# A change to a kernel

A Trainium2 kernel in Tile for eight cores. Each change is traced through the code before it is run; then its result is given, and at the end why.

## The inputs

From the reference program:

~~~python
D_MODEL = 1024
BATCH = 1
SEQ = 1024
DEPTH = 1
D_ATTN = D_MODEL // 2
HEAD_DIM_A = 64
N_HEADS_A = D_ATTN // HEAD_DIM_A
DILATED_BRANCHES = ((128, 1), (512, 4), (2048, 16))
BAND_BLOCK = 128
D_MLSTM = D_MODEL // 2
N_HEADS_M = 4
HEAD_DIM_M = D_MLSTM // N_HEADS_M
CONV_WIDTH = 4
MLSTM_CHUNK = 128
D_MIX = D_ATTN + D_MLSTM
PROJ_WIDTHS = (D_ATTN, D_ATTN, D_ATTN, D_MLSTM, D_MLSTM, D_MLSTM, N_HEADS_M, N_HEADS_M)
N_EXPERTS = 32
TOP_K = 4
D_EXPERT = D_MODEL
SWIGLU_LIMIT = 7.0
SWIGLU_ALPHA = 1.702
MOE_BLOCK = 128
DEEPNORM_ALPHA = (2 * DEPTH) ** 0.25
DEEPNORM_BETA = (8 * DEPTH) ** -0.25
LN_EPS = 1e-5
RMS_EPS = 1e-6
kernel_name = "hymba_dilated_mlstm_moe_deepnorm"
~~~

The reference program's inputs, by name, type and shape, before any split over the cores:

~~~text
x: bfloat16 [1, 1024, 1024]
w_in: bfloat16 [1, 1024, 3080]
conv_w: bfloat16 [1, 4, 512]
conv_b: bfloat16 [1, 512]
w_mq: bfloat16 [1, 4, 128, 128]
w_mk: bfloat16 [1, 4, 128, 128]
b_igate: bfloat16 [1, 4]
b_fgate: bfloat16 [1, 4]
mnorm_g: bfloat16 [1, 512]
w_out: bfloat16 [1, 1024, 1024]
ln1_g: bfloat16 [1, 1024]
ln1_b: bfloat16 [1, 1024]
w_router: bfloat16 [1, 1024, 32]
b_router: bfloat16 [1, 32]
w_gate: bfloat16 [1, 32, 1024, 1024]
b_gate: bfloat16 [1, 32, 1024]
w_up: bfloat16 [1, 32, 1024, 1024]
b_up: bfloat16 [1, 32, 1024]
w_down: bfloat16 [1, 32, 1024, 1024]
b_down: bfloat16 [1, 32, 1024]
ln2_g: bfloat16 [1, 1024]
ln2_b: bfloat16 [1, 1024]
~~~

## The kernel

This version passes the check below. Parts that the changes do not touch are left out, as marked.

~~~python
import numpy as np
import concourse.bass as bass
from concourse import mybir
BF = mybir.dt.bfloat16
F32 = mybir.dt.float32
U32 = mybir.dt.uint32
ALU = mybir.AluOpType
ACT = mybir.ActivationFunctionType
AX = mybir.AxisListType
ALPHA = 2.0 ** 0.25
NEG = -1.0e30
GROUPS = [list(range(8))]
def input_shard_spec():
    ab = ("core_a", "core_b")
    abh = ("core_a", "core_b", "hbm")
    return {
        "conv_w": (None, None, ab),
        "conv_b": (None, ab),
        "w_mq": (None, ab, None, None),
        "w_mk": (None, ab, None, None),
        "b_igate": (None, ab),
        "b_fgate": (None, ab),
        "w_gate": (None, abh, None, None),
        "b_gate": (None, abh, None),
        "w_up": (None, abh, None, None),
        "b_up": (None, abh, None),
        "w_down": (None, abh, None, None),
        "b_down": (None, abh, None),
    }
def _consts():
    p = np.arange(128)[:, None]
    f = np.arange(128)[None, :]
    z = np.zeros((128, 128), np.float32)
    causal_qk = np.where(f <= p, 0.0, NEG)
    prev_qk = np.where(f >= p, 0.0, NEG)
    blk_qk = np.where((f <= p) & (f // 64 == p // 64), 0.0, NEG)
    causal_kq = np.where(f >= p, 0.0, NEG)
    next_kq = np.where(p >= f, 0.0, NEG)
    blk_kq = np.where((f >= p) & (f // 64 == p // 64), 0.0, NEG)
    ident = np.eye(128)
    tri_strict = (p < f).astype(np.float32)
    ones = np.ones((128, 128))
    oneso = np.full((128, 128), 1.0 / 128)
    iota = np.broadcast_to(np.arange(256)[None, :], (128, 256))
    vals = np.zeros((128, 8, 2))
    vals[:, :, 0] = p
    vals[:, :, 1] = np.arange(8)[None, :]
    sel = np.zeros((128, 4, 128))
    for e in range(4):
        sel[e, e] = 1
    sel = sel.reshape(128, 512)
    bf = np.concatenate([prev_qk, causal_qk, blk_qk, causal_kq, next_kq, blk_kq, ident, tri_strict, ones, oneso,
                         iota, vals.reshape(128, 16), sel], 1).astype(np.float32)
    tri = (p <= f).astype(np.float32)
    dump = (1024 + np.arange(128))[:, None] + np.zeros((1, 8))
    f32 = np.concatenate([ident, tri, ones, causal_kq, dump], 1).astype(np.float32)
    return bf, f32
DBG = {}
DBGT = {}
def kernel(tc, ins, outs):
    nc = tc.nc
    cbf_np, cf_np = _consts()
    cbf_d = nc.inline_tensor(cbf_np.astype(mybir.dt.np(BF)), "cbf")
    cf_d = nc.inline_tensor(cf_np, "cf")
    hall = nc.dram_tensor("hall", [1024, 1024], BF)
    ypart = nc.dram_tensor("ypart", [1152, 1024], BF)
    out = outs[0]
    x = ins["x"]
    w_in = ins["w_in"]
    pid = nc.partition_id()
    hd = pid // 2
    def dump(name, ap):
        if name in DBGT:
            nc.sync.dma_start(out=DBGT[name][tuple(slice(None) for _ in DBGT[name].shape)], in_=ap)
    with tc.sbuf_pool(name="wpool", bufs=4) as wpool, tc.sbuf_pool(name="keep", bufs=1) as keep, \
            tc.psum_pool(name="ps", bufs=4) as psp:
        def ps(dt=F32, shape=None):
            return psp.tile(shape or [128, 1024], dt, name="ps", tag="ps")
        cb = keep.tile([128, cbf_np.shape[1]], BF, name="cb")
        cf = keep.tile([128, cf_np.shape[1]], F32, name="cf")
        m_prev_cur = cb[:, 0:256]
        m_cur = cb[:, 128:256]
        m_blk = cb[:, 256:384]
        mT_cur_next = cb[:, 384:640]
        mT_cur = cb[:, 384:512]
        mT_blk = cb[:, 640:768]
        idb = cb[:, 768:896]
        tri_s = cb[:, 896:1024]
        ones_b = cb[:, 1024:1152]
        ones_o = cb[:, 1152:1280]
        iota_c = cb[:, 1280:1536]
        vals = cb[:, 1536:1552].rearrange("p (r v) -> p r v", v=2)
        sel = cb[:, 1552:2064].rearrange("p (e f) -> p e f", e=4)
        idf = cf[:, 0:128]
        tri_f = cf[:, 128:256]
        ones_f = cf[:, 256:384]
        mTf = cf[:, 384:512]
        dumprow = cf[:, 512:520]
        xo = keep.tile([128, 1024], BF, name="xo")
        g1 = keep.tile([128, 1024], BF, name="g1")
        b1 = keep.tile([128, 1024], BF, name="b1")
        g2 = keep.tile([128, 1024], BF, name="g2")
        b2 = keep.tile([128, 1024], BF, name="b2")
        wr = keep.tile([128, 8, 32], BF, name="wr")
        brt = keep.tile([128, 32], BF, name="brt")
        bge = keep.tile([128, 4, 8], BF, name="bge")
        bue = keep.tile([128, 4, 8], BF, name="bue")
        bde = keep.tile([4, 1024], BF, name="bde")
        hres = keep.tile([128, 1024], F32, name="hres")
        mix = tc.sbuf_pool(name="mix", bufs=1)
        mx_ = mix.__enter__()
        b16 = tc.sbuf_pool(name="b16", bufs=2)
        b16p = b16.__enter__()
        b2c = tc.sbuf_pool(name="b2", bufs=16)
        b2p = b2c.__enter__()
        f4c = tc.sbuf_pool(name="f4", bufs=4)
        f4p = f4c.__enter__()
        def b2t(shape, name):
            return b2p.tile(shape, BF, name=name, tag="b2")
        def f4t(shape, name):
            return f4p.tile(shape, F32, name=name, tag="f4")
        xs = b16p.tile([128, 8, 1024], BF, name="xs", tag="b16")
        xT = b16p.tile([128, 8, 1024], BF, name="xT", tag="b16")
# ... lines 124 to 127 left out
        ws = mx_.tile([128, 8, 386], BF, name="ws")
        def wcol(c0, n, o):
            src = w_in[0, :, bass.ds(c0, n)].rearrange("(k p) c -> p k c", p=128)
            nc.sync.dma_start(out=ws[:, :, o:o + n], in_=src, allow_slow_non_contiguous=True)
# ... lines 132 to 139 left out
        cw = mx_.tile([128, 4], BF, name="cw")
        nc.sync.dma_start(out=cw[:], in_=ins["conv_w"][0].rearrange("w c -> c w"), allow_slow_non_contiguous=True)
        cbias = mx_.tile([128, 1], BF, name="cbias")
        nc.sync.dma_start(out=cbias[:], in_=ins["conv_b"][0].rearrange("(c o) -> c o", o=1), allow_slow_non_contiguous=True)
        wmqk = mx_.tile([128, 2, 128], BF, name="wmqk")
        nc.sync.dma_start(out=wmqk[:, 0, :], in_=ins["w_mq"][0, 0])
        nc.sync.dma_start(out=wmqk[:, 1, :], in_=ins["w_mk"][0, 0])
        big = mx_.tile([128, 2], BF, name="big")
        nc.sync.dma_start(out=big[:, 0:1], in_=ins["b_igate"][0].partition_broadcast(128), allow_slow_non_contiguous=True)
        nc.sync.dma_start(out=big[:, 1:2], in_=ins["b_fgate"][0].partition_broadcast(128), allow_slow_non_contiguous=True)
        wom = mx_.tile([128, 8, 512], BF, name="wom")
        nc.sync.dma_start(out=wom[:], in_=w_in[0, :, 2560:3072].rearrange("(k p) c -> p k c", p=128))
        mg = mx_.tile([128, 4], BF, name="mg")
        nc.sync.dma_start(out=mg[:], in_=ins["mnorm_g"][0].rearrange("(g p) -> p g", p=128), allow_slow_non_contiguous=True)
        nc.sync.dma_start(out=xo[:], in_=x[0, bass.ds(pid * 128, 128), :])
        for tl, nm in ((g1, "ln1_g"), (b1, "ln1_b"), (g2, "ln2_g"), (b2, "ln2_b")):
            nc.sync.dma_start(out=tl[:], in_=ins[nm][0].partition_broadcast(128))
        nc.sync.dma_start(out=wr[:], in_=ins["w_router"][0].rearrange("(k p) c -> p k c", p=128))
        nc.sync.dma_start(out=brt[:], in_=ins["b_router"][0].partition_broadcast(128))
        for tl, nm in ((bge, "b_gate"), (bue, "b_up")):
            nc.sync.dma_start(out=tl[:], in_=ins[nm][0].rearrange("e (k p) -> p e k", p=128), allow_slow_non_contiguous=True)
        nc.sync.dma_start(out=bde[:], in_=ins["b_down"][0])
        wts = {}
        def load_w(i, pool):
            e, nm = i // 3, ("w_gate", "w_up", "w_down")[i % 3]
            w = pool.tile([128, 8, 1024], BF, name="wt", tag="wt")
            for hf in range(2):
                nc.sync.dma_start(out=w[:, 4 * hf:4 * hf + 4, :],
                                  in_=ins[nm][0, e, 512 * hf:512 * hf + 512, :].rearrange("(k p) c -> p k c", p=128))
            wts[e, nm] = w
        zt = b2t([128, 1024], "zt")
        nc.gpsimd.memset(zt[:], 0.0)
        for t in range(8):
            nc.sync.dma_start(out=ypart[128 * t:128 * t + 128, :], in_=zt[:])
        for i in range(4):
            load_w(i, wpool)
        for t in range(8):
            p = ps(BF, [128, 8, 128])
            for d in range(8):
                nc.tensor.transpose(p[:, d, :], xs[:, t, 128 * d:128 * d + 128], idb)
            (nc.vector.tensor_copy if t % 2 else nc.scalar.copy)(xT[:, :, 128 * t:128 * t + 128], p[:])
        xTo = b2t([128, 8, 128], "xTo")
        nc.vector.tensor_copy(xTo[:], xT[:, :, bass.ds(pid * 128, 128)])
        def proj(o, n):
            p = ps()
            for h in range(2):
                for d in range(8):
                    nc.tensor.matmul(p[0:n, 512 * h:512 * h + 512], ws[:, d, o:o + n], xT[:, d, 512 * h:512 * h + 512],
                                     start=d == 0, stop=d == 7)
            return p
        p = proj(256, 128)
        xm = b2t([128, 1028], "xm")
        nc.vector.memset(xm[:, 0:4], 0.0)
        nc.vector.tensor_copy(xm[:, 4:1028], p[:])
        dg = mx_.tile([128, 4, 128], BF, name="dg")
        cwf = mx_.tile([128, 5], F32, name="cwf")
        nc.vector.tensor_copy(cwf[:, 0:4], cw[:])
        nc.vector.tensor_copy(cwf[:, 4:5], cbias[:])
        cbh = mx_.tile([128, 1], F32, name="cbh")
# ... lines 199 to 201 left out
        pg = ps(F32, [128, 8, 2])
# ... lines 203 to 205 left out
        gi = mx_.tile([128, 8], F32, name="gi")
        gf = mx_.tile([128, 8], F32, name="gf")
        bigf = mx_.tile([128, 2], F32, name="bigf")
# ... lines 209 to 231 left out
        wo = b16p.tile([128, 8, 1024], BF, name="wo", tag="b16")
# ... lines 233 to 238 left out
        va = mx_.tile([128, 3, 8, 128], BF, name="va")
# ... lines 240 to 256 left out
        mxs = mx_.tile([128, 24], BF, name="mxs")
        def s4(tl, r, b0, n):
            return tl[:, bass.ds(r + 512 * b0, n, step=4)]
        for g in range(2):
# ... lines 261 to 310 left out
        first = [True, True]
        def pv(cols, vt, pt, span):
            halves = span
            st = False
            for hh in halves:
                if first[hh]:
                    st = True
                    first[hh] = False
            nc.tensor.matmul(cols, vt, pt, start=st, stop=False, skip_group_check=True)
# ... lines 320 to 347 left out
        for cur, tot in groups:
# ... lines 349 to 355 left out
            pt = ptpool.tile([128, 1024], BF, name="pt")
# ... lines 357 to 392 left out
        lf = mx_.tile([128, 8], F32, name="lf")
        t1 = mx_.tile([128, 8], F32, name="t1")
# ... lines 395 to 402 left out
        G = mx_.tile([128, 8], F32, name="G")
        nc.vector.tensor_copy(G[:], pG[:])
        bj = mx_.tile([128, 8], F32, name="bj")
        nc.vector.tensor_tensor(bj[:], gi[:], G[:], ALU.subtract)
        pGb, pbb = ps(F32, [128, 8, 128]), ps(F32, [128, 8, 128])
        for src, pp in ((G, pGb), (bj, pbb)):
            for c in range(8):
                nc.tensor.matmul(pp[:, c, :], src[:, c:c + 1].to_broadcast([128, 128]), idf, start=c % 4 == 0, stop=c % 4 == 3, skip_group_check=True)
        zer = mx_.tile([128, 1], F32, name="zer")
        nc.gpsimd.memset(zer[:], 0.0)
        Bb = mx_.tile([128, 8, 128], F32, name="Bb")
        nc.vector.tensor_tensor_scan(Bb[:].rearrange("p c t -> p (c t)"), pbb[:].rearrange("p c t -> p (c t)"), zer[:].to_broadcast([128, 1024]), 0.0, ALU.max, ALU.max)
        negm = mx_.tile([64, 1024], F32, name="negm")
        nc.vector.scalar_tensor_tensor(negm[:], pGb[0:64].rearrange("p c t -> p (c t)"), -1.0, Bb[0:64].rearrange("p c t -> p (c t)"), ALU.mult, ALU.subtract)
        Bend = mx_.tile([128, 8], F32, name="Bend")
        nc.vector.tensor_copy(Bend[:], Bb[:, :, 127])
        wcol_ = mx_.tile([128, 8], F32, name="wcol_")
        nc.vector.tensor_tensor(wcol_[:], bj[:], Bend[:], ALU.subtract)
        nc.scalar.activation(wcol_[:], wcol_[:], ACT.Exp)
        dcol = mx_.tile([128, 8], F32, name="dcol")
        nc.vector.tensor_tensor(dcol[:, 1:8], Bend[:, 0:7], Bend[:, 1:8], ALU.subtract)
        nc.scalar.activation(dcol[:, 1:8], dcol[:, 1:8], ACT.Exp)
        X = f4t([128, 8, 128], "X")
        nc.vector.tensor_tensor(X[:], mTf.unsqueeze(1).to_broadcast([128, 8, 128]), Bb[:], ALU.subtract)
        E = b2t([128, 8, 128], "E")
# ... lines 428 to 437 left out
        PT = b2t([128, 8, 128], "PT")
# ... lines 439 to 444 left out
        C = f4t([128, 8, 128], "C")
# ... lines 446 to 455 left out
        snd = b2t([128, 1024], "snd")
# ... lines 457 to 461 left out
        dn = f4t([64, 1024], "dn")
# ... lines 463 to 473 left out
        tho = mx_.tile([128, 4, 128], F32, name="tho")
        nc.scalar.activation(tho[:], pm[:], ACT.Tanh, scale=0.5)
        mgf = mx_.tile([128, 4], F32, name="mgf")
# ... lines 477 to 482 left out
        with tc.collective(replica_groups=GROUPS, shared_outs=[rcv[:]], sems=1) as cc:
            inc = cc.remote_dma_broadcast_einops(rcv[:], snd[:].rearrange("p (s t) -> p s t", s=8), remote_sem=cc.sems[0],
                                                 rearrange="R p S t -> S p R t")
            cc.wait_inc(cc.sems[0], inc, acquire=[rcv[:]])
        epsr = mx_.tile([128, 1], F32, name="epsr")
        nc.vector.memset(epsr[:], 1e-6)
# ... lines 489 to 494 left out
        rs = mx_.tile([128, 4, 128], BF, name="rs")
# ... lines 496 to 504 left out
        py = ps()
# ... lines 506 to 508 left out
        epsl = keep.tile([128, 1], F32, name="epsl")
        nc.vector.memset(epsl[:], 1e-5)
        def layer_norm(z, gt, bt, dst):
            st = keep.tile([128, 2, 6], F32, name="lnst")
            for h in range(2):
                nc.vector.bn_stats(st[:, h, :], z[:, 512 * h:512 * h + 512])
            mv = keep.tile([128, 2], F32, name="lnmv")
            nc.vector.bn_aggr(mv[:], st[:].rearrange("p a b -> p (a b)"))
            rstd = keep.tile([128, 1], F32, name="lnr")
            nc.scalar.activation(rstd[:], mv[:, 1:2], ACT.Ln, bias=epsl[:])
            nc.scalar.activation(rstd[:], rstd[:], ACT.Exp, scale=-0.5)
            nc.vector.tensor_scalar(z[:], z[:], mv[:, 0:1], rstd[:], ALU.subtract, ALU.mult)
            nc.vector.tensor_tensor(z[:], z[:], gt[:], ALU.mult)
            nc.vector.tensor_tensor(dst, z[:], bt[:], ALU.add)
        nc.vector.scalar_tensor_tensor(hres[:], xo[:], ALPHA, py[:], ALU.mult, ALU.add)
        layer_norm(hres, g1, b1, hres[:])
        dump("h", hres[:])
        hb = b2t([128, 1024], "hb")
        nc.scalar.copy(hb[:], hres[:])
        pt_ = ps(F32, [128, 8, 128])
        for d in range(8):
            nc.tensor.transpose(pt_[:, d, :], hres[:, 128 * d:128 * d + 128], idf)
        hT = f4t([128, 8, 128], "hT")
        nc.vector.tensor_copy(hT[:, 0:4], pt_[:, 0:4])
        nc.scalar.copy(hT[:, 4:8], pt_[:, 4:8])
        wrf = mx_.tile([128, 8, 32], F32, name="wrf")
        nc.gpsimd.tensor_copy(wrf[:], wr[:])
        pl = ps(F32, [128, 32])
        for d in range(8):
            nc.tensor.matmul(pl[:], hT[:, d, :], wrf[:, d, :], start=d == 0, stop=d == 7)
        lg = mx_.tile([128, 32], F32, name="lg")
        nc.vector.tensor_tensor(lg[:], pl[:], brt[:], ALU.add)
        v8 = mx_.tile([128, 8], F32, name="v8")
        nc.vector.max(v8[:], lg[:])
        nm = mx_.tile([128, 1], F32, name="nm")
        nc.vector.tensor_scalar(nm[:], v8[:, 0:1], -1.0, None, ALU.mult)
        ex = mx_.tile([128, 32], F32, name="ex")
        nc.scalar.activation(ex[:], lg[:], ACT.Exp, bias=nm[:])
        gsum = mx_.tile([128, 1], F32, name="gsum")
        gts = mx_.tile([128, 32], F32, name="gts")
        nc.vector.scalar_tensor_tensor(gts[:], lg[:], v8[:, 3:4], ex[:], ALU.is_ge, ALU.mult, accum_out=gsum[:])
        nc.vector.reciprocal(gsum[:], gsum[:])
        nc.vector.tensor_scalar(gts[:], gts[:], gsum[:], None, ALU.mult)
        dump("gts", gts[:])
        gall = keep.tile([128, 8, 32], F32, name="gall")
        with tc.collective(replica_groups=GROUPS, shared_outs=[gall[:], hall[:, :]], sems=2) as cc:
            i1 = cc.remote_dma_broadcast_einops(gall[:], gts[:], remote_sem=cc.sems[0], repeat="R p c -> S p R c")
            i2 = cc.remote_dma_broadcast_einops(hall[:, :], hb[:], remote_sem=cc.sems[1], repeat="R p c -> S (R p) c")
            cc.wait_inc(cc.sems[0], i1, acquire=[gall[:]])
            cc.wait_inc(cc.sems[1], i2, acquire=[hall[:, :]])
        ptp.__exit__(None, None, None)
        f4c.__exit__(None, None, None)
        b2c.__exit__(None, None, None)
        b16.__exit__(None, None, None)
        mix.__exit__(None, None, None)
        with tc.sbuf_pool(name="w2", bufs=3) as w2, tc.sbuf_pool(name="moe", bufs=1) as mo, tc.sbuf_pool(name="moe2", bufs=2) as mo2:
            G4 = mo.tile([128, 8, 4], F32, name="G4")
            nc.vector.tensor_copy(G4[:], gall[:, :, bass.ds(pid * 4, 4)])
            M4 = mo.tile([128, 8, 4], BF, name="M4")
            nc.vector.tensor_scalar(M4[:], G4[:], 0.0, None, ALU.is_gt)
            pp = ps(F32, [128, 8, 4])
            nc.tensor.matmul(pp[:], tri_s, M4[:], start=True, stop=False, skip_group_check=True)
            for r in range(7):
                nc.tensor.matmul(pp[:, r + 1:8, :], ones_b, M4[:, r:r + 1, :].to_broadcast([128, 7 - r, 4]), start=False, stop=r == 6, skip_group_check=True)
            pos = mo.tile([128, 8, 4], F32, name="pos")
            nc.vector.scalar_tensor_tensor(pos[:], pp[:], 5000.0, M4[:], ALU.subtract, ALU.mult)
            nc.vector.tensor_scalar(pos[:], pos[:], 5000.0, None, ALU.add)
            V = mo.tile([128, 8, 4, 5], BF, name="V")
            nc.vector.memset(V[:], 1.0)
            nc.vector.tensor_copy(V[:, :, :, 0:2], vals.unsqueeze(2).to_broadcast([128, 8, 4, 2]))
            nc.vector.tensor_copy(V[:, :, :, 2], G4[:])
            gl = mo.tile([128, 8, 4], F32, name="gl")
            nc.vector.tensor_tensor(gl[:], G4[:], V[:, :, :, 2], ALU.subtract)
            nc.vector.tensor_copy(V[:, :, :, 3], gl[:])
            pidx = ps(F32, [128, 8, 5])
            gat = mo.tile([128, 8], F32, name="gat")
            ix = mo.tile([128, 8], U32, name="ix")
            ixs = mo.tile([128, 8], U32, name="ixs")
            sidx = mo.tile([128, 8, 5], F32, name="sidx")
            fidx = mo.tile([128, 8], F32, name="fidx")
            fs = mo.tile([128, 8], F32, name="fs")
            for e in range(4):
                S = mo2.tile([128, 8, 256], BF, name="S")
                for r in range(8):
                    nc.vector.tensor_scalar(S[:, r, :], iota_c, pos[:, r, e:e + 1], None, ALU.is_equal)
                for h in range(2):
                    for r in range(8):
                        nc.tensor.matmul(pidx[:, 2 * e + h, :], S[:, r, 128 * h:128 * h + 128], V[:, r, e, :], start=(r == 0 and e == 0 and h == 0), stop=r == 7, skip_group_check=True)
                sl = slice(2 * e, 2 * e + 2)
                nc.vector.tensor_copy(sidx[:, sl, :], pidx[:, sl, :])
                nc.vector.tensor_tensor(gat[:, sl], sidx[:, sl, 2], sidx[:, sl, 3], ALU.add)
                nc.vector.scalar_tensor_tensor(fidx[:, sl], sidx[:, sl, 1], 128.0, sidx[:, sl, 0], ALU.mult, ALU.add)
                nc.vector.tensor_copy(ix[:, sl], fidx[:, sl])
                nc.vector.tensor_tensor(fs[:, sl], fidx[:, sl], dumprow[:, sl], ALU.subtract)
                nc.vector.tensor_tensor(fs[:, sl], fs[:, sl], sidx[:, sl, 4], ALU.mult)
                nc.vector.tensor_tensor(fs[:, sl], fs[:, sl], dumprow[:, sl], ALU.add)
                nc.vector.tensor_copy(ixs[:, sl], fs[:, sl])
            dump("ix", ix[:])
            bgf = mo.tile([128, 4, 8], F32, name="bgf")
            buf_ = mo.tile([128, 4, 8], F32, name="buf_")
            nc.vector.tensor_copy(bgf[:], bge[:])
            nc.vector.tensor_scalar(buf_[:], bue[:], 1.0, None, ALU.add)
            def expert(e, h):
                k = 2 * e + h
                xg = mo2.tile([128, 1024], BF, name="xg")
                nc.gpsimd.indirect_dma_start(out=xg[:], out_offset=None, in_=hall[:, :],
                                             in_offset=bass.IndirectOffsetOnAxis(ap=ix[:, k:k + 1], axis=0))
                pt2 = ps(BF, [128, 8, 128])
                for d in range(8):
                    nc.tensor.transpose(pt2[:, d, :], xg[:, 128 * d:128 * d + 128], idb)
                xgT = mo2.tile([128, 8, 128], BF, name="xgT")
                nc.vector.tensor_copy(xgT[:, 0:4], pt2[:, 0:4])
                nc.scalar.copy(xgT[:, 4:8], pt2[:, 4:8])
                hd_ = mo2.tile([128, 8, 128], BF, name="hd_")
                for t in range(8):
                    p = ps(F32, [128, 2, 512])
                    for j, nm in enumerate(("w_gate", "w_up")):
                        for d in range(8):
                            nc.tensor.matmul(p[:, j, 0:128], wts[e, nm][:, d, 128 * t:128 * t + 128], xgT[:, d, :], start=d == 0, stop=d == 7)
                    g = mo2.tile([128, 128], F32, name="g_")
                    u = mo2.tile([128, 128], F32, name="u_")
                    s = mo2.tile([128, 128], F32, name="s_")
                    nc.vector.tensor_scalar(g[:], p[:, 0, 0:128], bgf[:, e, t:t + 1], 7.0, ALU.add, ALU.min)
                    nc.scalar.activation(s[:], g[:], ACT.Tanh, scale=0.851)
                    nc.vector.tensor_scalar(u[:], p[:, 1, 0:128], buf_[:, e, t:t + 1], 8.0, ALU.add, ALU.min)
                    nc.vector.scalar_tensor_tensor(s[:], s[:], 1.0, g[:], ALU.add, ALU.mult)
                    nc.vector.scalar_tensor_tensor(hd_[:, t, :], u[:], -6.0, s[:], ALU.max, ALU.mult)
                pd = ps()
                for hh in range(2):
                    o = pd[:, 512 * hh:512 * hh + 512]
                    nc.tensor.matmul(o, sel[0:4, e, :], bde2[:, 512 * hh:512 * hh + 512], start=True, stop=False)
                    for t in range(8):
                        nc.tensor.matmul(o, hd_[:, t, :], wts[e, "w_down"][:, t, 512 * hh:512 * hh + 512], start=False, stop=t == 7)
                ye = mo2.tile([128, 1024], BF, name="ye")
                nc.scalar.mul(ye[:], pd[:], gat2[:, k:k + 1])
                nc.gpsimd.indirect_dma_start(out=ypart[:, :], out_offset=bass.IndirectOffsetOnAxis(ap=ixs[:, k:k + 1], axis=0),
                                             in_=ye[:], in_offset=None, compute_op=ALU.add)
            bde2 = mo.tile([4, 1024], BF, name="bde2")
            nc.vector.tensor_scalar(bde2[:], bde[:], 2.0, None, ALU.mult)
            gat2 = mo.tile([128, 8], F32, name="gat2")
            nc.vector.tensor_scalar(gat2[:], gat[:], 0.5, None, ALU.mult)
            for i in range(4, 7):
                load_w(i, w2)
            for e in range(4):
                for h in range(2):
                    expert(e, h)
                for i in ((7, 8, 9), (10, 11), (), ())[e]:
                    load_w(i, w2 if i == 11 else wpool)
            ysum = mo.tile([128, 1024], BF, name="ysum")
            with tc.collective(replica_groups=GROUPS, shared_outs=[ysum[:]], shared_ins=[ypart[:, :]], sems=1) as cc:
                inc = cc.remote_dma_broadcast_einops(ysum[:], ypart[0:1024, :], remote_sem=cc.sems[0], reduce="R (S p) c -> S p c", op=ALU.add)
                cc.wait_inc(cc.sems[0], inc, acquire=[ysum[:]], acquire_for_writing=[ypart[:, :]])
            dump("ysum", ysum[:])
            z = mo.tile([128, 1024], F32, name="z")
            nc.vector.scalar_tensor_tensor(z[:], hres[:], ALPHA, ysum[:], ALU.mult, ALU.add)
            ob = mo.tile([128, 1024], BF, name="ob")
            layer_norm(z, g2, b2, ob[:])
            oall = mo.tile([128, 8, 1024], BF, name="oall")
            with tc.collective(replica_groups=GROUPS, shared_outs=[oall[:]], sems=1) as cc:
                inc = cc.remote_dma_broadcast_einops(oall[:], ob[:], remote_sem=cc.sems[0], repeat="R p c -> S p R c")
                cc.wait_inc(cc.sems[0], inc, acquire=[oall[:]])
            nc.sync.dma_start(out=out[0].rearrange("(r p) c -> p r c", p=128), in_=oall[:])
~~~

## The check

Each version is built for the chip and then run in the instruction-level simulator with its race detector on. The run must end, and the outputs must be finite and agree with the reference within bounds. A version can fail by a data race, a semaphore race, a deadlock, NaN or inf, wrong values, a read of memory that it has not written, or a refusal by the build. The simulator fills memory that was never written with NaN and refuses most reads of bytes that still belong to an earlier tile. Tile gives a tile its slot at its first write; tiles of one tag take their slots in the order in which the code first writes them, while other ready work may be reordered; a deadlock over slots is found when the kernel is built.

## Change 1, to the kernel above

~~~diff
--- before.py
+++ after.py
@@ -4,6 +4,8 @@
 BF = mybir.dt.bfloat16
 F32 = mybir.dt.float32
 U32 = mybir.dt.uint32
+I32 = mybir.dt.int32
+CAP = 256
 ALU = mybir.AluOpType
 ACT = mybir.ActivationFunctionType
 AX = mybir.AxisListType
@@ -41,28 +43,24 @@
     tri_strict = (p < f).astype(np.float32)
     ones = np.ones((128, 128))
     oneso = np.full((128, 128), 1.0 / 128)
-    iota = np.broadcast_to(np.arange(256)[None, :], (128, 256))
-    vals = np.zeros((128, 8, 2))
-    vals[:, :, 0] = p
-    vals[:, :, 1] = np.arange(8)[None, :]
-    sel = np.zeros((128, 4, 128))
-    for e in range(4):
-        sel[e, e] = 1
-    sel = sel.reshape(128, 512)
+    iota = np.broadcast_to(np.arange(1, 257)[None, :], (128, 256))
+    vals = np.ones((128, 8, 4, 5))
+    vals[:, :, :, 0] = p[:, :, None]
+    vals[:, :, :, 1] = 128 * np.arange(8)[None, :, None] - 1024
     bf = np.concatenate([prev_qk, causal_qk, blk_qk, causal_kq, next_kq, blk_kq, ident, tri_strict, ones, oneso,
-                         iota, vals.reshape(128, 16), sel], 1).astype(np.float32)
+                         iota, vals.reshape(128, 160)], 1).astype(np.float32)
     tri = (p <= f).astype(np.float32)
-    dump = (1024 + np.arange(128))[:, None] + np.zeros((1, 8))
+    dump = np.concatenate([1024 + p, -p], 1)
     f32 = np.concatenate([ident, tri, ones, causal_kq, dump], 1).astype(np.float32)
     return bf, f32
-DBG = {}
+DBG = {'snd':([128,1024],BF),'h':([128,1024],F32),'gts':([128,32],F32),'ysum':([128,1024],BF)}
 DBGT = {}
 def kernel(tc, ins, outs):
     nc = tc.nc
     cbf_np, cf_np = _consts()
     cbf_d = nc.inline_tensor(cbf_np.astype(mybir.dt.np(BF)), "cbf")
     cf_d = nc.inline_tensor(cf_np, "cf")
-    hall = nc.dram_tensor("hall", [1024, 1024], BF)
+    hall = nc.dram_tensor("hall", [1152, 1024], BF)
     ypart = nc.dram_tensor("ypart", [1152, 1024], BF)
     out = outs[0]
     x = ins["x"]
@@ -73,7 +71,9 @@
         if name in DBGT:
             nc.sync.dma_start(out=DBGT[name][tuple(slice(None) for _ in DBGT[name].shape)], in_=ap)
     with tc.sbuf_pool(name="wpool", bufs=4) as wpool, tc.sbuf_pool(name="keep", bufs=1) as keep, \
-            tc.psum_pool(name="ps", bufs=4) as psp:
+            tc.sbuf_pool(name="keep2", bufs=1) as keep2:
+        psc = tc.psum_pool(name="ps", bufs=4)
+        psp = psc.__enter__()
         def ps(dt=F32, shape=None):
             return psp.tile(shape or [128, 1024], dt, name="ps", tag="ps")
         cb = keep.tile([128, cbf_np.shape[1]], BF, name="cb")
@@ -89,13 +89,13 @@
         ones_b = cb[:, 1024:1152]
         ones_o = cb[:, 1152:1280]
         iota_c = cb[:, 1280:1536]
-        vals = cb[:, 1536:1552].rearrange("p (r v) -> p r v", v=2)
-        sel = cb[:, 1552:2064].rearrange("p (e f) -> p e f", e=4)
+        vals = cb[:, 1536:1696].rearrange("p (r e v) -> p r e v", e=4, v=5)
         idf = cf[:, 0:128]
         tri_f = cf[:, 128:256]
         ones_f = cf[:, 256:384]
         mTf = cf[:, 384:512]
-        dumprow = cf[:, 512:520]
+        slot_hi = cf[:, 512:513]
+        slot_neg = cf[:, 513:514]
         xo = keep.tile([128, 1024], BF, name="xo")
         g1 = keep.tile([128, 1024], BF, name="g1")
         b1 = keep.tile([128, 1024], BF, name="b1")
@@ -105,7 +105,7 @@
         brt = keep.tile([128, 32], BF, name="brt")
         bge = keep.tile([128, 4, 8], BF, name="bge")
         bue = keep.tile([128, 4, 8], BF, name="bue")
-        bde = keep.tile([4, 1024], BF, name="bde")
+        bde = keep.tile([128, 4, 8], BF, name="bde")
         hres = keep.tile([128, 1024], F32, name="hres")
         mix = tc.sbuf_pool(name="mix", bufs=1)
         mx_ = mix.__enter__()
@@ -156,9 +156,8 @@
             nc.sync.dma_start(out=tl[:], in_=ins[nm][0].partition_broadcast(128))
         nc.sync.dma_start(out=wr[:], in_=ins["w_router"][0].rearrange("(k p) c -> p k c", p=128))
         nc.sync.dma_start(out=brt[:], in_=ins["b_router"][0].partition_broadcast(128))
-        for tl, nm in ((bge, "b_gate"), (bue, "b_up")):
+        for tl, nm in ((bge, "b_gate"), (bue, "b_up"), (bde, "b_down")):
             nc.sync.dma_start(out=tl[:], in_=ins[nm][0].rearrange("e (k p) -> p e k", p=128), allow_slow_non_contiguous=True)
-        nc.sync.dma_start(out=bde[:], in_=ins["b_down"][0])
         wts = {}
         def load_w(i, pool):
             e, nm = i // 3, ("w_gate", "w_up", "w_down")[i % 3]
@@ -171,6 +170,7 @@
         nc.gpsimd.memset(zt[:], 0.0)
         for t in range(8):
             nc.sync.dma_start(out=ypart[128 * t:128 * t + 128, :], in_=zt[:])
+        nc.sync.dma_start(out=hall[1024:1152, :], in_=zt[:])
         for i in range(4):
             load_w(i, wpool)
         for t in range(8):
@@ -523,8 +523,6 @@
         nc.vector.scalar_tensor_tensor(hres[:], xo[:], ALPHA, py[:], ALU.mult, ALU.add)
         layer_norm(hres, g1, b1, hres[:])
         dump("h", hres[:])
-        hb = b2t([128, 1024], "hb")
-        nc.scalar.copy(hb[:], hres[:])
         pt_ = ps(F32, [128, 8, 128])
         for d in range(8):
             nc.tensor.transpose(pt_[:, d, :], hres[:, 128 * d:128 * d + 128], idf)
@@ -545,115 +543,181 @@
         ex = mx_.tile([128, 32], F32, name="ex")
         nc.scalar.activation(ex[:], lg[:], ACT.Exp, bias=nm[:])
         gsum = mx_.tile([128, 1], F32, name="gsum")
-        gts = mx_.tile([128, 32], F32, name="gts")
+        gts = keep.tile([128, 32], F32, name="gts")
         nc.vector.scalar_tensor_tensor(gts[:], lg[:], v8[:, 3:4], ex[:], ALU.is_ge, ALU.mult, accum_out=gsum[:])
         nc.vector.reciprocal(gsum[:], gsum[:])
         nc.vector.tensor_scalar(gts[:], gts[:], gsum[:], None, ALU.mult)
         dump("gts", gts[:])
         gall = keep.tile([128, 8, 32], F32, name="gall")
-        with tc.collective(replica_groups=GROUPS, shared_outs=[gall[:], hall[:, :]], sems=2) as cc:
-            i1 = cc.remote_dma_broadcast_einops(gall[:], gts[:], remote_sem=cc.sems[0], repeat="R p c -> S p R c")
-            i2 = cc.remote_dma_broadcast_einops(hall[:, :], hb[:], remote_sem=cc.sems[1], repeat="R p c -> S (R p) c")
-            cc.wait_inc(cc.sems[0], i1, acquire=[gall[:]])
-            cc.wait_inc(cc.sems[1], i2, acquire=[hall[:, :]])
+        V = keep.tile([128, 8, 4, 5], BF, name="V")
+        nc.gpsimd.tensor_copy(V[:], vals)
         ptp.__exit__(None, None, None)
         f4c.__exit__(None, None, None)
         b2c.__exit__(None, None, None)
         b16.__exit__(None, None, None)
+        hb = keep2.tile([128, 1024], BF, name="hb")
+        nc.scalar.copy(hb[:], hres[:])
         mix.__exit__(None, None, None)
-        with tc.sbuf_pool(name="w2", bufs=3) as w2, tc.sbuf_pool(name="moe", bufs=1) as mo, tc.sbuf_pool(name="moe2", bufs=2) as mo2:
+        psc.__exit__(None, None, None)
+        with tc.sbuf_pool(name="w2", bufs=3) as w2, tc.sbuf_pool(name="moe", bufs=1) as mo, tc.sbuf_pool(name="moe2", bufs=2) as mo2, \
+                tc.psum_pool(name="psg", bufs=3) as psg, tc.psum_pool(name="psd", bufs=2) as psd, tc.psum_pool(name="pst", bufs=3) as pst:
+            NE = (mybir.EngineType.PE, mybir.EngineType.DVE, mybir.EngineType.Activation)
+            bgf = mo.tile([128, 4, 8], F32, name="bgf")
+            buf_ = mo.tile([128, 4, 8], F32, name="buf_")
+            bdf = mo.tile([128, 4, 8], F32, name="bdf")
+            nc.vector.tensor_copy(bgf[:], bge[:])
+            nc.vector.tensor_scalar(buf_[:], bue[:], 1.0, None, ALU.add)
+            nc.vector.tensor_copy(bdf[:], bde[:])
+            gw = [mo.tile([128, 8, CAP], BF, name=f"gw{i}") for i in range(2)]
+            uw = [mo.tile([128, 8, CAP], BF, name=f"uw{i}") for i in range(2)]
+            sw = [mo.tile([128, 8, CAP], BF, name=f"sw{i}") for i in range(2)]
+            yw = [mo.tile([128, 8, CAP], BF, name=f"yw{i}") for i in range(2)]
+            for tl in gw + uw + sw + yw:
+                nc.gpsimd.memset(tl[:], 0.0)
+            xg = [mo.tile([128, 1024], BF, name=f"xg{k}") for k in range(8)]
             G4 = mo.tile([128, 8, 4], F32, name="G4")
+            M4 = mo.tile([128, 8, 4], BF, name="M4")
+            pos = mo.tile([128, 8, 4], F32, name="pos")
+            gat = mo.tile([128, 8], F32, name="gat")
+            ix = mo.tile([128, 8], U32, name="ix")
+            acol = mo.tile([128, 8], F32, name="acol")
+            cnt = mo.tile([1, 8], I32, name="cnt")
+            cntf = mo.tile([1, 4], F32, name="cntf")
+            def slots(S, pidx, e, h, k0):
+                for r in range(8):
+                    nc.tensor.matmul(pidx, S[:, r, 128 * h:128 * h + 128], V[:, r, e, :], start=(r == 0 and h == 0), stop=r == 7,
+                                     skip_group_check=True)
+            def index(pidx, ixo, gto, ac):
+                sx = mo2.tile([128, 2, 5], F32, name="sx")
+                n = pidx.shape[1]
+                nc.vector.tensor_copy(sx[:, 0:n], pidx)
+                pidx = sx[:, 0:n]
+                nc.vector.scalar_tensor_tensor(ac, pidx[:, :, 4], slot_neg, pidx[:, :, 0], ALU.mult, ALU.add)
+                nc.vector.scalar_tensor_tensor(ixo, pidx[:, :, 1], slot_hi, ac, ALU.add, ALU.add)
+                nc.vector.tensor_tensor(gto, pidx[:, :, 2], pidx[:, :, 3], ALU.add)
+            with tc.collective(replica_groups=GROUPS, shared_outs=[gall[:], hall[0:1024, :]], sems=2) as cc:
+                i1 = cc.remote_dma_broadcast_einops(gall[:], gts[:], remote_sem=cc.sems[0], repeat="R p c -> S p R c")
+                i2 = cc.remote_dma_broadcast_einops(hall[0:1024, :], hb[:], remote_sem=cc.sems[1], repeat="R p c -> S (R p) c")
+                cc.wait_inc(cc.sems[0], i1, acquire=[gall[:]])
+                cc.wait_inc(cc.sems[1], i2, acquire=[hall[0:1024, :]])
             nc.vector.tensor_copy(G4[:], gall[:, :, bass.ds(pid * 4, 4)])
-            M4 = mo.tile([128, 8, 4], BF, name="M4")
             nc.vector.tensor_scalar(M4[:], G4[:], 0.0, None, ALU.is_gt)
-            pp = ps(F32, [128, 8, 4])
+            pp = pst.tile([128, 8, 4], F32, name="pp", tag="pst")
             nc.tensor.matmul(pp[:], tri_s, M4[:], start=True, stop=False, skip_group_check=True)
             for r in range(7):
                 nc.tensor.matmul(pp[:, r + 1:8, :], ones_b, M4[:, r:r + 1, :].to_broadcast([128, 7 - r, 4]), start=False, stop=r == 6, skip_group_check=True)
-            pos = mo.tile([128, 8, 4], F32, name="pos")
-            nc.vector.scalar_tensor_tensor(pos[:], pp[:], 5000.0, M4[:], ALU.subtract, ALU.mult)
-            nc.vector.tensor_scalar(pos[:], pos[:], 5000.0, None, ALU.add)
-            V = mo.tile([128, 8, 4, 5], BF, name="V")
-            nc.vector.memset(V[:], 1.0)
-            nc.vector.tensor_copy(V[:, :, :, 0:2], vals.unsqueeze(2).to_broadcast([128, 8, 4, 2]))
+            pcn = pst.tile([1, 4], F32, name="pcn", tag="pst")
+            for r in range(8):
+                nc.tensor.matmul(pcn[:], ones_b[:, 0:1], M4[:, r, :], start=r == 0, stop=r == 7)
+            nc.vector.scalar_tensor_tensor(pos[:], pp[:], 1.0, M4[:], ALU.add, ALU.mult)
             nc.vector.tensor_copy(V[:, :, :, 2], G4[:])
-            gl = mo.tile([128, 8, 4], F32, name="gl")
-            nc.vector.tensor_tensor(gl[:], G4[:], V[:, :, :, 2], ALU.subtract)
-            nc.vector.tensor_copy(V[:, :, :, 3], gl[:])
-            pidx = ps(F32, [128, 8, 5])
-            gat = mo.tile([128, 8], F32, name="gat")
-            ix = mo.tile([128, 8], U32, name="ix")
-            ixs = mo.tile([128, 8], U32, name="ixs")
-            sidx = mo.tile([128, 8, 5], F32, name="sidx")
-            fidx = mo.tile([128, 8], F32, name="fidx")
-            fs = mo.tile([128, 8], F32, name="fs")
+            nc.vector.tensor_tensor(V[:, :, :, 3], G4[:], V[:, :, :, 2], ALU.subtract)
             for e in range(4):
-                S = mo2.tile([128, 8, 256], BF, name="S")
+                S = mo2.tile([128, 8, CAP], BF, name="S")
                 for r in range(8):
                     nc.vector.tensor_scalar(S[:, r, :], iota_c, pos[:, r, e:e + 1], None, ALU.is_equal)
+                pidx = pst.tile([128, 2, 5], F32, name="pidx", tag="pst")
                 for h in range(2):
-                    for r in range(8):
-                        nc.tensor.matmul(pidx[:, 2 * e + h, :], S[:, r, 128 * h:128 * h + 128], V[:, r, e, :], start=(r == 0 and e == 0 and h == 0), stop=r == 7, skip_group_check=True)
+                    slots(S, pidx[:, h, :], e, h, 0)
                 sl = slice(2 * e, 2 * e + 2)
-                nc.vector.tensor_copy(sidx[:, sl, :], pidx[:, sl, :])
-                nc.vector.tensor_tensor(gat[:, sl], sidx[:, sl, 2], sidx[:, sl, 3], ALU.add)
-                nc.vector.scalar_tensor_tensor(fidx[:, sl], sidx[:, sl, 1], 128.0, sidx[:, sl, 0], ALU.mult, ALU.add)
-                nc.vector.tensor_copy(ix[:, sl], fidx[:, sl])
-                nc.vector.tensor_tensor(fs[:, sl], fidx[:, sl], dumprow[:, sl], ALU.subtract)
-                nc.vector.tensor_tensor(fs[:, sl], fs[:, sl], sidx[:, sl, 4], ALU.mult)
-                nc.vector.tensor_tensor(fs[:, sl], fs[:, sl], dumprow[:, sl], ALU.add)
-                nc.vector.tensor_copy(ixs[:, sl], fs[:, sl])
-            dump("ix", ix[:])
-            bgf = mo.tile([128, 4, 8], F32, name="bgf")
-            buf_ = mo.tile([128, 4, 8], F32, name="buf_")
-            nc.vector.tensor_copy(bgf[:], bge[:])
-            nc.vector.tensor_scalar(buf_[:], bue[:], 1.0, None, ALU.add)
-            def expert(e, h):
-                k = 2 * e + h
-                xg = mo2.tile([128, 1024], BF, name="xg")
-                nc.gpsimd.indirect_dma_start(out=xg[:], out_offset=None, in_=hall[:, :],
-                                             in_offset=bass.IndirectOffsetOnAxis(ap=ix[:, k:k + 1], axis=0))
-                pt2 = ps(BF, [128, 8, 128])
-                for d in range(8):
-                    nc.tensor.transpose(pt2[:, d, :], xg[:, 128 * d:128 * d + 128], idb)
-                xgT = mo2.tile([128, 8, 128], BF, name="xgT")
-                nc.vector.tensor_copy(xgT[:, 0:4], pt2[:, 0:4])
-                nc.scalar.copy(xgT[:, 4:8], pt2[:, 4:8])
-                hd_ = mo2.tile([128, 8, 128], BF, name="hd_")
-                for t in range(8):
-                    p = ps(F32, [128, 2, 512])
-                    for j, nm in enumerate(("w_gate", "w_up")):
-                        for d in range(8):
-                            nc.tensor.matmul(p[:, j, 0:128], wts[e, nm][:, d, 128 * t:128 * t + 128], xgT[:, d, :], start=d == 0, stop=d == 7)
-                    g = mo2.tile([128, 128], F32, name="g_")
-                    u = mo2.tile([128, 128], F32, name="u_")
-                    s = mo2.tile([128, 128], F32, name="s_")
-                    nc.vector.tensor_scalar(g[:], p[:, 0, 0:128], bgf[:, e, t:t + 1], 7.0, ALU.add, ALU.min)
-                    nc.scalar.activation(s[:], g[:], ACT.Tanh, scale=0.851)
-                    nc.vector.tensor_scalar(u[:], p[:, 1, 0:128], buf_[:, e, t:t + 1], 8.0, ALU.add, ALU.min)
-                    nc.vector.scalar_tensor_tensor(s[:], s[:], 1.0, g[:], ALU.add, ALU.mult)
-                    nc.vector.scalar_tensor_tensor(hd_[:, t, :], u[:], -6.0, s[:], ALU.max, ALU.mult)
-                pd = ps()
-                for hh in range(2):
-                    o = pd[:, 512 * hh:512 * hh + 512]
-                    nc.tensor.matmul(o, sel[0:4, e, :], bde2[:, 512 * hh:512 * hh + 512], start=True, stop=False)
-                    for t in range(8):
-                        nc.tensor.matmul(o, hd_[:, t, :], wts[e, "w_down"][:, t, 512 * hh:512 * hh + 512], start=False, stop=t == 7)
-                ye = mo2.tile([128, 1024], BF, name="ye")
-                nc.scalar.mul(ye[:], pd[:], gat2[:, k:k + 1])
-                nc.gpsimd.indirect_dma_start(out=ypart[:, :], out_offset=bass.IndirectOffsetOnAxis(ap=ixs[:, k:k + 1], axis=0),
-                                             in_=ye[:], in_offset=None, compute_op=ALU.add)
-            bde2 = mo.tile([4, 1024], BF, name="bde2")
-            nc.vector.tensor_scalar(bde2[:], bde[:], 2.0, None, ALU.mult)
-            gat2 = mo.tile([128, 8], F32, name="gat2")
-            nc.vector.tensor_scalar(gat2[:], gat[:], 0.5, None, ALU.mult)
+                index(pidx[:], ix[:, sl], gat[:, sl], acol[:, sl])
+                if e == 0:
+                    nc.vector.tensor_scalar(cnt[:, 0:4], pcn[:], 1.0, float(CAP), ALU.max, ALU.min)
+                    nc.vector.reduce_max(cnt[:, 4:5], pcn[:], axis=AX.X)
+                for h in range(2):
+                    k = 2 * e + h
+                    nc.gpsimd.indirect_dma_start(out=xg[k][:], out_offset=None, in_=hall[:, :],
+                                                 in_offset=bass.IndirectOffsetOnAxis(ap=ix[:, k:k + 1], axis=0))
+            engs = {"PE": nc.tensor, "DVE": nc.vector, "ACT": nc.scalar}
+            regs = []
+            for e in range(4):
+                n = nc.values_load(cnt[:, e:e + 1], engines=NE, min_val=1, max_val=CAP,
+                                   skip_runtime_bounds_check_because="the count is clamped to 1..CAP when it is written")
+                rr = {}
+                for nm, en in engs.items():
+                    rr[nm] = en.shape_register(e)
+                    en.move_shape([rr[nm]], [[(1, n)]])
+                regs.append(rr)
             for i in range(4, 7):
                 load_w(i, w2)
+            def dyn(ap, rr, eng):
+                return ap.shape_from_register(rr[eng]) if rr else ap
+            def tr(xs_, w):
+                xgT = mo2.tile([128, 8, CAP], BF, name="xgT")
+                for h, xh in enumerate(xs_):
+                    p = pst.tile([128, 8, 128], BF, name="pt", tag="pst")
+                    for d in range(8):
+                        nc.tensor.transpose(p[:, d, :], xh[:, 128 * d:128 * d + 128], idb)
+                    nc.vector.tensor_copy(xgT[:, 0:4, 128 * h:128 * h + 128], p[:, 0:4])
+                    nc.scalar.copy(xgT[:, 4:8, 128 * h:128 * h + 128], p[:, 4:8])
+                return xgT
+            def gu(e, t, xgT, W, rr):
+                par = e % 2
+                p = psg.tile([128, 2, CAP], F32, name="pg", tag="psg")
+                for j, nm in enumerate(("w_gate", "w_up")):
+                    for d in range(8):
+                        nc.tensor.matmul(dyn(p[:, j, 0:W], rr, "PE"), wts[e, nm][:, d, 128 * t:128 * t + 128], dyn(xgT[:, d, 0:W], rr, "PE"),
+                                         start=(j == 0 and d == 0), stop=d == 7, skip_group_check=True)
+                g, u, s = gw[par][:, t, 0:W], uw[par][:, t, 0:W], sw[par][:, t, 0:W]
+                nc.vector.tensor_scalar(dyn(g, rr, "DVE"), dyn(p[:, 0, 0:W], rr, "DVE"), bgf[:, e, t:t + 1], 7.0, ALU.add, ALU.min)
+                nc.scalar.activation(dyn(s, rr, "ACT"), dyn(g, rr, "ACT"), ACT.Sigmoid, scale=1.702)
+                nc.vector.tensor_scalar(dyn(u, rr, "DVE"), dyn(p[:, 1, 0:W], rr, "DVE"), buf_[:, e, t:t + 1], 8.0, ALU.add, ALU.min)
+                nc.vector.scalar_tensor_tensor(u, u, -6.0, g, ALU.max, ALU.mult)
+                nc.vector.tensor_tensor(s, s, u, ALU.mult)
+            def dn(e, dt, W, rr):
+                par = e % 2
+                p = psd.tile([128, 512], F32, name="pd", tag="psd")
+                for t in range(8):
+                    nc.tensor.matmul(dyn(p[:, 0:W], rr, "PE"), wts[e, "w_down"][:, t, 128 * dt:128 * dt + 128], dyn(sw[par][:, t, 0:W], rr, "PE"),
+                                     start=t == 0, stop=t == 7)
+                nc.scalar.activation(dyn(yw[par][:, dt, 0:W], rr, "ACT"), dyn(p[:, 0:W], rr, "ACT"), ACT.Identity, bias=bdf[:, e, dt:dt + 1])
+            def fin(e, h, gcol, icol):
+                par = e % 2
+                p = pst.tile([128, 8, 128], BF, name="pf", tag="pst")
+                for d in range(8):
+                    nc.tensor.transpose(p[:, d, :], yw[par][:, d, 128 * h:128 * h + 128], idb)
+                ye = mo2.tile([128, 8, 128], BF, name="ye")
+                nc.vector.tensor_scalar(ye[:, 0:4], p[:, 0:4], gcol, None, ALU.mult)
+                nc.scalar.mul(ye[:, 4:8], p[:, 4:8], gcol)
+                nc.gpsimd.indirect_dma_start(out=ypart[:, :], out_offset=bass.IndirectOffsetOnAxis(ap=icol, axis=0),
+                                             in_=ye[:].rearrange("p a b -> p (a b)"), in_offset=None, compute_op=ALU.add)
+            def fin2(e):
+                for h in range(2):
+                    k = 2 * e + h
+                    fin(e, h, gat[:, k:k + 1], ix[:, k:k + 1])
+            xt = tr(xg[0:2], CAP)
             for e in range(4):
-                for h in range(2):
-                    expert(e, h)
+                for t in range(8):
+                    gu(e, t, xt, CAP, regs[e])
+                    if t == 1 and e:
+                        fin2(e - 1)
+                if e < 3:
+                    xt = tr(xg[2 * e + 2:2 * e + 4], CAP)
+                for dt in range(8):
+                    dn(e, dt, CAP, regs[e])
                 for i in ((7, 8, 9), (10, 11), (), ())[e]:
                     load_w(i, w2 if i == 11 else wpool)
+            fin2(3)
+            nmax = nc.values_load(cnt[:, 4:5], min_val=0, max_val=1024, skip_runtime_bounds_check_because="a count of the 1024 tokens")
+            with tc.If(nmax > CAP):
+                for e in range(4):
+                    for i in range(3):
+                        load_w(3 * e + i, wpool)
+                    for b in range(CAP // 128, 8):
+                        S = mo2.tile([128, 8, CAP], BF, name="S")
+                        for r in range(8):
+                            nc.vector.tensor_scalar(S[:, r, 0:128], iota_c[:, 0:128], 128.0 * b, pos[:, r, e:e + 1], ALU.add, ALU.is_equal)
+                        pidx = pst.tile([128, 1, 5], F32, name="pidx", tag="pst")
+                        slots(S, pidx[:, 0, :], e, 0, 0)
+                        index(pidx[:], ix[:, 0:1], gat[:, 0:1], acol[:, 0:1])
+                        nc.gpsimd.indirect_dma_start(out=xg[0][:], out_offset=None, in_=hall[:, :],
+                                                     in_offset=bass.IndirectOffsetOnAxis(ap=ix[:, 0:1], axis=0))
+                        xt = tr(xg[0:1], 128)
+                        for t in range(8):
+                            gu(e, t, xt, 128, None)
+                        for dt in range(8):
+                            dn(e, dt, 128, None)
+                        fin(e, 0, gat[:, 0:1], ix[:, 0:1])
             ysum = mo.tile([128, 1024], BF, name="ysum")
             with tc.collective(replica_groups=GROUPS, shared_outs=[ysum[:]], shared_ins=[ypart[:, :]], sems=1) as cc:
                 inc = cc.remote_dma_broadcast_einops(ysum[:], ypart[0:1024, :], remote_sem=cc.sems[0], reduce="R (S p) c -> S p c", op=ALU.add)
~~~

### Trace

1. The diff, hunk by hunk.
   - Head: `I32` and `CAP = 256` are new.
   - Constants: `iota` now runs 1 to 256. `vals` is [128,8,4,5]. `sel` goes. `dump` has two columns, `1024 + p` and `-p`. `DBG` is filled and `hall` gets 1152 rows.
   - Pools: `keep2` is added, and the `ps` pool is entered by hand.
   - Views: `vals` is `cb[:, 1536:1696]`. `slot_hi` and `slot_neg` are `cf` columns 512 and 513.
   - `bde` becomes [128,4,8] and is loaded like `bge`. `hall[1024:1152]` is zeroed from `zt`.
   - `hb` moves to `keep2`; `gts` and `V` move to `keep`. The collective moves into the MoE block.
   - MoE block: three PSUM pools, and eight [128,8,CAP] work tiles. Eight `xg` tiles, a count `cnt`, shape registers, a transposed down projection, and an overflow branch under `tc.If`.

2. Constants. The `cb` width before `iota` is 1280, then 256 + 160 gives 1696, as the view says. The `cf` width is 512 + 2 = 514, and both slices lie inside. Integers up to 256 and multiples of 128 from -1024 to -128 are exact in bf16. `DBG` is not read by the printed code, and `dump` tests `DBGT`, which is empty.

3. Index arithmetic. Is an empty slot sent to a legal row? `pos = (pp + 1) * M4` gives 0 for an unchosen token and 1, 2, ... for chosen ones. `iota_c` starts at 1, so zero never matches. For a filled slot s holding token p of block r: `ac = -s + p`, and `ixo = (128r - 1024) + (1024 + s) + (p - s) = 128r + p`. For an empty one, `ac = 0` and `ixo = 1024 + s`. The maximum is 1151, inside both `hall` and `ypart`. The gather reads rows zeroed by `hall[1024:1152, :]`, and the indices in one scatter are distinct.

4. Writers of `V`: `nc.gpsimd.tensor_copy(V[:], vals)` writes all five columns. Columns 2 and 3 are then overwritten with the high and low parts of the gate, and column 4 stays 1. The GpSimd copy is SBUF to SBUF. `hb` is written from `hres` before the collective reads it. Both named sources have a writer.

5. PSUM space. `psg` [128,2,256] F32 is 2048 B, one bank, times 3. `psd` is 2048 B, times 2. `pst` at its widest is 8*128*2 = 2048 B, times 3. That is eight banks exactly, and `ps` was closed before.

6. Written bits. In `gu`, `start=(j == 0 and d == 0)` clears the whole bank once. The first matmul of j = 1 finds clear bits and overwrites, and its next seven add. This is the idiom the Trainium skill's PSUM page gives for two groups in disjoint columns of a bank. In `slots`, h = 0, r = 0 clears and h = 1 overwrites its own five columns. In the overflow call h = 0 starts a fresh tile. `pcn` has a start at r = 0. These close.

7. Dynamic widths. Suppose n = 130. `g`, `s` and `u` are written in 130 columns, while `scalar_tensor_tensor(u, u, -6.0, g, ...)` and `tensor_tensor(s, s, u, ...)` cover 256. Columns 130 to 255 hold the zeros of `nc.gpsimd.memset(tl[:], 0.0)` for experts 0 and 1, and finite leftovers for 2 and 3. `yw` is likewise zeroed. An empty slot has gate 0, so `fin` adds 0 to its dump row. The count is clamped to 1..256 before `values_load`; `cnt[:, 4:5]` is written by `reduce_max`, and columns 5 to 7 are not read. How a shape register is ordered by the builder is not stated in the Trainium skill.

8. Expert arithmetic. `g = min(x + b, 7)`, `s = sigmoid(1.702 g)`, and `u` is clipped to -6..8 with the 1 included. The product matches the former tanh form, whose doubled bias and halved gate are both gone. `bde` with `"e (k p) -> p e k"` puts the bias of row 128*dt + p on partition p, the layout `dn` produces. The `fin` transposes restore token rows.

9. Weight slots. Loads 0 to 3 fill `wpool`, and 4 to 6 fill `w2`. After e = 0, loads 7, 8, 9 take the slots of 0, 1, 2. After e = 1, load 10 takes that of 3 and load 11 that of 4, both finished. Inside `tc.If`, each load waits only on earlier experts. No cycle appears.

10. SBUF space. The MoE block gained eight 4 KiB tiles and six more `xg` buffers, so a sum is due. Bytes per partition, first the large pools open together:
    - `wpool`: 4 * 16384 = 65536.
    - `w2`: 3 * 16384 = 49152.
    - `gw`, `uw`, `sw`, `yw`: 8 * (8*256*2) = 32768.
    - `xg0` to `xg7`: 8 * 2048 = 16384.
    - `ysum` 2048, `z` 4096, `ob` 2048, `oall` 16384: 24576.
    - `moe2`, two buffers each: `S` 4096, `xgT` 4096, `ye` 2048, `sx` at least 40: 20560.
    
    Subtotal: 208976.

11. The rest of that moment.
    - `keep`: `cb` 3392, `cf` 2056, five rows tiles 10240, `wr` 512, `brt` 64, three biases 192, `hres` 4096, `gts` 128, `gall` 1024, `V` 320. That is 22024 before the norm scraps.
    - `keep2`: `hb` 2048.
    - Small tiles of `mo`: `bgf`, `buf_`, `bdf` 384, `G4` 128, `M4` 64, `pos` 128, and five of at most 32: above 800.
    
    Total: 208976 + 22024 + 2048 + 800 = 233848.

12. Against what limit? The Trainium skill's SBUF page gives 224 KiB active, 229376 bytes, and about 208 KiB, 212992 bytes, usable after the descriptor scratch. The sum is over the first by 4472 and over the second by 20856. Unlisted `keep` tiles could only add.

13. Does the passing version fit on the same count? `wpool` 65536, `w2` 49152 and the same final tiles 24576. Two-buffer tiles are `S` 4096, `xg`, `xgT`, `hd_`, `ye` 8192 and `g_`, `u_`, `s_` 1536, giving 27648. `keep` is about 24400 and the small tiles about 4000. The sum is near 195300, inside 212992. The change adds 32768 + 16384, and saves 7088 in `moe2` and about 4 KiB elsewhere.

14. Could tiles overlay? `gw0`, `xg0` and `oall` carry different names with no shared tag, in a pool with `bufs=1`, so each has its own slot, reserved until `mo` closes. Only reuse by lifetime across tags would save the version, and no printed line asks for it. If the list tiles did share one tag, `gw1` would need the slot of `gw0`, which is read later, and slots would deadlock. The distinct `name=f"gw{i}"` speaks against that.

15. Weighing. The index, PSUM, dynamic-width and weight-slot questions close. The riskiest new accesses otherwise are the shape-register operands, covered by the memsets. The space excess is met at build, on every schedule, before anything runs. The forecast is a refusal for lack of SBUF, with the remaining doubt on how the allocator reuses space inside `mo`.

Verdict before the run: the build refuses it (chance of passing: 24 in 100).

### Result

The version was refused by the build.

~~~text
ValueError: Not enough space for pool "moe" with 72.84375 kb per partition, max_allocated=0 in MemoryType.SB. There was 72.15625 kb per partition left
Pool allocated at kernel.py:562
~~~

## Trying a fix

Steps 10 to 14 found this. Pool "moe" asks 72.84375 kb, including 24 kb for `ysum`, `z`, `ob` and `oall`; 72.15625 are left, and "moe2" likely still needs about 20.125. The tail can reuse the expert weights' finished `w2` slots.

~~~diff
--- before.py
+++ after.py
@@ -719,14 +719,14 @@
                             dn(e, dt, 128, None)
                         fin(e, 0, gat[:, 0:1], ix[:, 0:1])
-            ysum = mo.tile([128, 1024], BF, name="ysum")
+            ysum = w2.tile([128, 1024], BF, name="ysum", tag="wt")
             with tc.collective(replica_groups=GROUPS, shared_outs=[ysum[:]], shared_ins=[ypart[:, :]], sems=1) as cc:
                 inc = cc.remote_dma_broadcast_einops(ysum[:], ypart[0:1024, :], remote_sem=cc.sems[0], reduce="R (S p) c -> S p c", op=ALU.add)
                 cc.wait_inc(cc.sems[0], inc, acquire=[ysum[:]], acquire_for_writing=[ypart[:, :]])
             dump("ysum", ysum[:])
-            z = mo.tile([128, 1024], F32, name="z")
+            z = w2.tile([128, 1024], F32, name="z", tag="wt")
             nc.vector.scalar_tensor_tensor(z[:], hres[:], ALPHA, ysum[:], ALU.mult, ALU.add)
-            ob = mo.tile([128, 1024], BF, name="ob")
+            ob = w2.tile([128, 1024], BF, name="ob", tag="wt")
             layer_norm(z, g2, b2, ob[:])
-            oall = mo.tile([128, 8, 1024], BF, name="oall")
+            oall = w2.tile([128, 8, 1024], BF, name="oall", tag="wt")
             with tc.collective(replica_groups=GROUPS, shared_outs=[oall[:]], sems=1) as cc:
                 inc = cc.remote_dma_broadcast_einops(oall[:], ob[:], remote_sem=cc.sems[0], repeat="R p c -> S p R c")
~~~

"moe" falls to 48.84375 kb; with 20.125 for "moe2" the sum is 68.96875, inside 72.15625. `w2` stays at three 16 kb slots: `ysum`, `z` and `ob` follow finished weights, and `oall` follows `ysum` once `z` is computed, so no slot cycle appears. The remaining doubt is a second fault hidden by the refusal, in the shape registers, the `tc.If` branch or the collectives. Chance of passing: 66 in 100.

The patched version passed the check.

The run confirms that the four moved tiles make room for "moe" and the pools after it; the patched version was not run on a chip. It cures the fault and keeps the whole change. What it gives up is some early readiness: `oall`, fourth tile on the three `w2` slots, waits for a slot, by the forecast that of `ysum` after `z`. A pool opened after `moe` closes could hold the tail instead.

## Why change 1 failed

A pool reserves the sum over its tags, each at its largest tile times `bufs`, whether or not the lifetimes meet. The message's figure bears this out: it is the sum of the printed `mo` tiles, each rounded up to a multiple of 32 bytes, which adds 16 bytes for `cntf`. In the version before the change the tail also sat in "moe", but beside small tiles only, so the reservation fitted.

On a chip. The build refuses this version, so no program exists and nothing reaches a chip.

The trace in hindsight. The forecast of a refusal was right, by the right cause. Steps 10 to 12 decided it, and their sums recount correctly. The result settles step 14's doubt: `moe` is charged for all its tiles, with no overlay. It also answers step 12's choice of limit: the space left, plus `wpool`, `w2`, `keep2` and the printed `keep` tiles, comes within a few hundred bytes of 212992, not 229376. The trace's total lumps the pools together, while the message stops at `moe`. Step 7 left the ordering of shape registers open. The refusal could not settle it, but the patched version passed the check with those lines unchanged, so no second fault was hidden there for the simulated run.

To carry over. When a change adds tiles to a pool, add up every tag of that pool, each at its largest tile times `bufs`, late-phase tiles included, add the pools opened while it is open, and compare with what the pools already open before it leave of about 208 KiB per partition. Tiles used only after the loop still count, unless they share a tag whose slots are free by then, are placed with `offset=` on the bytes of finished tiles, or sit in a pool opened after the others close.
